# A change to a kernel

A Trainium2 kernel in raw Bass. Each change is traced through the code before it is run; then its result is given, and at the end why.

## The inputs

From the reference program:

~~~python
D_MODEL = 2048
BATCH = 1
SEQ = 512
DEPTH = 2
N_HEADS_MLA = 8
QK_NOPE_DIM = 128
QK_ROPE_DIM = 64
V_HEAD_DIM = 128
Q_LORA_RANK = 512
KV_LORA_RANK = 256
D_MLA = N_HEADS_MLA * V_HEAD_DIM
ROPE_THETA = 10000.0
Q_BLOCK = 128
POOL_WINDOWS = (2, 4, 8, 16)
N_POOL_GROUPS = 4
POOL_GROUP_DIM = 128
D_POOL = N_POOL_GROUPS * POOL_GROUP_DIM
N_CONV_HEADS = 4
CONV_HEAD_DIM = 128
D_CONV = N_CONV_HEADS * CONV_HEAD_DIM
CONV_WIDTH = 3
D_MIX = D_MLA + D_POOL + D_CONV
SPLIT_SIZES = (Q_LORA_RANK, KV_LORA_RANK, QK_ROPE_DIM, D_MLA, D_POOL, D_POOL, D_CONV, D_CONV, D_CONV, D_CONV)
D_IN_PROJ = sum(SPLIT_SIZES)
LN_EPS = 1e-5
RMS_EPS = 1e-6
DEEPNORM_ALPHA = (2 * DEPTH) ** 0.25
DEEPNORM_BETA = (8 * DEPTH) ** -0.25
DEPTH_2 = 1
D_MIX_2 = D_MODEL
WIDTH_A = D_MIX_2 // 2
WIDTH_B = D_MIX_2 - WIDTH_A
CHUNK = 128
HEADS_A = 8
DH_A = WIDTH_A // HEADS_A
HEADS_B = 16
DH_B = WIDTH_B // HEADS_B
EPS = 1e-6
D_IN = sum(SPLIT_SIZES_2)
_drawn_inputs = setup_inputs
def setup_inputs(seed=0):
    out = dict(first_inputs(seed))
    for name, value in second_inputs(seed + 1).items():
        if name != "x":
            out[name + "_2"] = value
    return out
def setup_inputs(seed=0):
    import zlib
    import numpy as np
    out = dict(_drawn_inputs(seed))
    spreads = {}
    factors = {'emb_ln_g': 4.664,
     'emb_ln_b': 4.542,
     'q_norm_g': 8.0,
     'kv_norm_g': 8.0,
     'pool_scale': 3.975,
     'b_out': 39.936,
     'ln_g': 3.599,
     'ln_b': 3.256,
     'b_ada_2': 15.752,
     'ln_v_b_2': 64.0,
     'norm_g_2': 2.765,
     'ln_v_g_2': 6.971,
     'b_s_2': 6.475}
    for name, (base, spread) in spreads.items():
        noise = np.random.default_rng([zlib.crc32(name.encode()), seed]).standard_normal(out[name].shape)
        drawn = base * np.exp(spread * noise) if base else spread * noise
        out[name] = __import__('jax').numpy.asarray(drawn.astype(out[name].dtype))
    for name, factor in factors.items():
        out[name] = (out[name] * factor).astype(out[name].dtype)
    return out
~~~

## The kernel

This version passes the check below. Parts that the changes do not touch are left out, as marked.

~~~python
import numpy as np
import concourse.bass as bass
from concourse import mybir
from concourse.alu_op_type import AluOpType as ALU
F32, F32R, BF16, I32 = mybir.dt.float32, mybir.dt.float32r, mybir.dt.bfloat16, mybir.dt.int32
ACT = mybir.ActivationFunctionType
AXX = mybir.AxisListType.X
P = 128
NT = 512
D = 2048
KT = D // P
DEPTH = 2
HEADS, NOPE, ROPE, VDIM = 8, 128, 64, 128
Q_LORA, KV_LORA = 512, 256
QB = NT // P
UNIT = 1024
SLOTS = 4
# ... lines 18 to 20 left out
LN_EPS, RMS_EPS = 1e-5, 1e-6
# ... lines 22 to 29 left out
T_Q = 34
T_KR = 38
IN_TILES = 39
EV_TILES = 38
POS_HEAD = 2 * IN_TILES
# ... lines 35 to 38 left out
B2_HEADS = 16
PAIRS = 8
DH2 = 64
A_HEADS = 8
# ... lines 43 to 49 stand in the diff
B2_UNITS = 2 * B2_STEPS
HB = DEPTH * HEADS
ADA_TILES = 3 * KT
ADA_UNITS = 2 * ADA_TILES
ADA_LAYER = ADA_UNITS // DEPTH
C_QG, C_KVG, C_PS, C_CW, C_BO, C_LG, C_LB = 0, 4, 6, 10, 22, 38, 54
LAYER_COLS = 70
E_G, E_B, E_NG, E_FG, E_BADA, E_BF = 0, 16, 32, 48, 64, 112
EXTRA_COLS = 113
SB0 = 16512
KB = 1024
OFF_XH, OFF_XL, OFF_Y, OFF_G = 0, 32 * KB, 64 * KB, 96 * KB
OFF_RAW, OFF_WH, OFF_WL = 128 * KB, 144 * KB, 160 * KB
OFF_A = 176 * KB
OFF_TAB = 195 * KB
OFF_P = 197 * KB
OFF_T = 202 * KB
# ... lines 67 to 70 left out
def build(nc, layers, extra, stream, wada, wsT, wpool, rows, cond, positions, invf, xT, outT):
    from contextlib import ExitStack
    ctx = ExitStack()
    with ctx:
# ... lines 75 to 81 left out
        def sem(name):
            return ctx.enter_context(nc.semaphore(name))
        XH = at("x_hi", [P, KT, NT], F32R, OFF_XH)
        XL = at("x_lo", [P, KT, NT], F32R, OFF_XL)
        Y = at("x_res", [P, KT, NT], F32, OFF_Y)
        G = at("mix", [P, KT, NT], F32, OFF_G)
        RAW = at("w_raw", [P, SLOTS, UNIT], F32, OFF_RAW)
        WH = at("w_hi", [P, SLOTS, UNIT], F32R, OFF_WH)
        WL = at("w_lo", [P, SLOTS, UNIT], F32R, OFF_WL)
# ... lines 91 to 104 left out
        SQ2 = at("squares2", [P, KT, NT], F32, OFF_XH)
        H32 = at("h_unshifted", [P, KT, NT], F32, OFF_XL)
        VA = at("v_a", [P, QB, WIDTH_A], F32, OFF_A)
        BN = at("bn", [P, QB, 2, 6], F32, OFF_P)
        MV = at("mean_var", [P, QB, 2], F32, OFF_P + 256)
# ... lines 110 to 115 left out
        T0 = at("tmp0", [P, NT], F32, OFF_T)
        U = at("conv_u", [P, NT + TAPS - 1], F32, OFF_P)
        Y1 = at("tmp1", [P, NT], F32, OFF_P + 2 * KB + 512)
        SB = at("shift", [P, NT], F32, OFF_A)
        CT = at("centred", [P, NT], F32, OFF_A + 2 * KB)
        SQ = at("squares", [P, NT], F32, OFF_A + 4 * KB)
# ... lines 122 to 127 stand in the diff
                               ("cols", DEPTH * LAYER_COLS, F32), ("ext_cols", EXTRA_COLS, F32),
                               ("mod_parts", ADA_UNITS, F32), ("stats", 32, F32), ("recips", 16, F32),
                               ("mod", ADA_TILES, F32), ("norm_gain", KT, F32), ("pick", 2 * B2_HEADS, F32R),
                               ("neg_pick1", P, F32R)):
            small[name] = at(name, [P, cols], dt, o)
            if name == "cols":
                assert DEPTH * LAYER_COLS >= P
                small["neg_pick0"] = at("neg_pick0", [P, P], F32R, o)
            o += -(-cols * (2 if dt == BF16 else 4) // 32) * 32
        IDN, ONES, MASK, COL, NP0, EXT, MODP, ST, RC, MOD, NG, PICK, NP1 = small.values()
        NPICK = (NP0, NP1)
        IDB = IDN[:, :].bitcast(BF16)[:, 1::2]
# ... lines 140 to 154 stand in the diff
        def col(l, c):
            return COL[:, bass.ds(l * LAYER_COLS + c, 1)]
        slot_uses = [len(range(s, LAYER_UNITS, SLOTS)) for s in range(SLOTS)]
        def unit(l, pos):
            return pos % SLOTS, l * LAYER_UNITS + pos, l * slot_uses[pos % SLOTS] + pos // SLOTS + 1
# ... lines 160 to 164 left out
        def step_units(l, s):
            if l < B2 and s >= LAYER_UNITS // 2:
# ... lines 167 to 172 stand in the diff
            l, pos, cols = step_units(l, s)
            for n in units:
                slot, before, uses = unit(l, pos + n)
                act.wait_ge(raw_in[slot], 16 * uses)
                if not (isinstance(l, int) and l == 0 and pos + n < SLOTS):
                    act.wait_ge(w_used, freed(l, pos + n))
                nc.scalar.activation(WH[:, slot, :cols[n]], RAW[:, slot, :cols[n]], ACT.Copy).then_inc(w_hi, 1)
        def split_lo(dve, l, s, units=(0, 1)):
            if l == B2 and s >= B2_STEPS:
                return
            l, pos, cols = step_units(l, s)
            for n in units:
                slot, before, uses = unit(l, pos + n)
                dve.wait_ge(w_hi, before + 1)
                nc.vector.tensor_tensor(out=WL[:, slot, :cols[n]], in0=RAW[:, slot, :cols[n]],
                                        in1=WH[:, slot, :cols[n]].bitcast(F32), op=ALU.subtract).then_inc(w_lo, 1)
        def products(out, wh, wl, xh, xl, first, last):
            nc.tensor.matmul(out, wh, xl, start=first, stop=False)
            nc.tensor.matmul(out, wl, xh, start=False, stop=False)
            return nc.tensor.matmul(out, wh, xh, start=False, stop=last)
        block = ctx.enter_context(nc.Block())
        @block.sync
        def _(sp):
            def load(l, pos):
                slot, before, uses = unit(l, pos)
                sp.dma_start(RAW[:, slot, :], stream[bass.ds(before, 1), :, :].rearrange("u p n -> p (u n)"))\
                  .then_inc(raw_in[slot], 16)
# ... lines 200 to 206 stand in the diff
            for pos in range(SLOTS):
                load(0, pos)
            def layer(l):
                for pos in range(SLOTS, LAYER_UNITS + SLOTS):
                    ll, pp = (l, pos) if pos < LAYER_UNITS else (l + 1, pos - LAYER_UNITS)
                    sp.wait_ge(w_lo, freed(ll, pp))
                    load(ll, pp)
            for l in range(DEPTH):
                layer(l)
            for pos in range(SLOTS, B2_UNITS):
                sp.wait_ge(w_lo, freed(B2, pos))
                load(B2, pos)
            for m in range(KT):
                sp.wait_ge(S["fin"], m + 1)
                sp.dma_start(outT[m], Y[:, m, :]).then_inc(S["stored"], 16)
            sp.wait_ge(S["stored"], 16 * KT)
        @block.gpsimd
        def _(pool):
# ... lines 225 to 233 stand in the diff
                                    pattern=[[-1, P]], channel_multiplier=1).then_inc(S["pool_set"], 1)
# ... lines 235 to 243 stand in the diff
                for i in range(QB):
                    pool.wait_ge(S["s_rc"], QB * h8 + i + 1)
                    pi = PR[:, poff(i):poff(i + 1)]
                    nc.gpsimd.tensor_scalar(pi, pi, ST[:, 12 + i:13 + i], None, ALU.mult).then_inc(S["p_norm"], 1)
# ... lines 248 to 253 left out
            def layer(l):
                pool.wait_ge(S["x_lo_s"], KT * (l + 1))
                pool.dma_start(WP[:, :, :], wpool[bass.ds(l, 1), :, :, :].rearrange("u p g n -> p (u g) n"))\
                    .then_inc(S["wpool_in"], 16)
                pool.dma_start(CONDB[:, :], cond.broadcast_to([P, D])).then_inc(S["cond_in"], 16)
# ... lines 259 to 280 left out
            for t in range(QB):
                pool.wait_ge(S["bn_set"], 3 * QB + 2 + t + 1)
# ... lines 283 to 295 left out
            for h in range(B2_HEADS):
                softmax_norm(HB + h)
                if h + 2 < B2_HEADS:
                    neg_pick(h + 2)
        @block.scalar
# ... lines 301 to 320 stand in the diff
            nc.scalar.activation(CS[:, :], T0[:, :], ACT.Sin).then_inc(S["cs_done"], 1)
            for s in range(2):
# ... lines 323 to 329 stand in the diff
                def evac(m, dst, func):
                    split(l, m + 2)
                    act.wait_ge(w_used, step_done(l, m))
                    return nc.scalar.activation(dst, PS[m % 2][:, :], func)
                for m in range(8):
                    evac(T_GATE + m, G[:, m, :], ACT.Silu).then_inc(S["in_ev"], 1)
                    if m == 0:
                        act.wait_ge(S["cond_in"], 16 * (l + 1))
                        nc.scalar.activation(CONDB[:, :], CONDB[:, :], ACT.Silu).then_inc(S["cond_silu"], 1)
                for j in range(GROUPS):
                    m = T_POOL + 2 * j
                    evac(m, G[:, 8 + j, :], ACT.Silu).then_inc(S["in_ev"], 1)
                    evac(m + 1, T0[:, :], ACT.Copy).then_inc(S["in_ev"], 1)
                for j in range(GROUPS):
# ... lines 344 to 347 left out
                    evac(m, T0[:, :], ACT.Copy).then_inc(S["in_ev"], 1)
# ... lines 349 to 435 left out
            def softmax_exp(hh, i, scale):
                act.wait_ge(S["s_nb"], QB * hh + i + 1)
                act.wait_ge(S["p_tr"], QB * hh)
                nc.scalar.activation(PR[:, poff(i):poff(i + 1)], PS[5 - i % 2][:, :P * (i + 1)], ACT.Exp,
                                     bias=ST[:, 4 + i:5 + i], scale=scale,
                                     accum_out=ST[:, 8 + i:9 + i]).then_inc(S["s_exp"], 1)
            def to_mix(l, k, n):
# ... lines 443 to 445 left out
                nc.scalar.activation(XH[:, k, :], G[:, k, :], ACT.Copy).then_inc(S["mix_hi"], 1)
            for l in range(DEPTH):
                layer(l)
            def rms_sd(r):
                act.wait_ge(S["r_v"], r + 1)
# ... lines 451 to 480 stand in the diff
            nc.scalar.activation(TV[0:16, :], U[0:16, 0:NT], ACT.Ln).then_inc(S["f_act"], 1)
            def q_hi(p):
                act.wait_ge(w_used, step_done(B2, T2_PAIR + 4 * p))
                act.wait_ge(S["s_mm"], QB * (HB + 2 * p))
                if p == 0:
                    act.wait_ge(S["sg_mm"], A_HEADS)
                nc.scalar.activation(QNH[:, :], PS[1][:, :], ACT.Copy, scale=Q2_SCALE).then_inc(S["qn_hi"], 1)
# ... lines 488 to 537 left out
            def mix2(k):
                if k >= 8:
                    act.wait_ge(S["pv_out"], HB + 2 * (k - 7))
                nc.scalar.activation(XH[:, k, :], G[:, k, :], ACT.Copy).then_inc(S["mix_hi"], 1)
# ... lines 542 to 554 left out
            half_split(T2_OUT + 2, 1)
            for m in range(KT):
# ... lines 557 to 563 stand in the diff
        def _(dve):
            V = nc.vector
            TT, TS, STT = V.tensor_tensor, V.tensor_scalar, V.scalar_tensor_tensor
            def split(l, s, units=(0, 1)):
                split_lo(dve, l, s, units)
                if l < B2 and 3 <= s <= T_KV + 1:
                    for n in range(ADA_LAYER * (s - 3) // (T_KV - 1), ADA_LAYER * (s - 2) // (T_KV - 1)):
                        ada(l, n)
            def ada(l, n):
                g = ADA_LAYER * l + n
                if n == 0:
                    dve.wait_ge(S["cond_silu"], l + 1)
# ... lines 576 to 582 left out
            dve.wait_ge(S["const_in"], 32)
            n = 0
            def rot(ins):
                nonlocal n
                n += 1
                ins.then_inc(S["rng"], 1)
                dve.wait_ge(S["rng"], n)
# ... lines 590 to 597 left out
            for part in (part1, part2, part3):
                rot(STT(out=posf[:, :], in0=turns[:, :], scalar=-part, in1=posf[:, :], op0=ALU.mult, op1=ALU.add))
            rot(TS(posf[:, :], posf[:, :], ST[:, 2:3], PI_BELOW, ALU.add, ALU.min))
            TS(posf[:, :], posf[:, :], -PI_BELOW, None, ALU.max).then_inc(S["ang"], 1)
            for s in range(2):
                split(0, s)
            def stat(n, k):
# ... lines 605 to 672 stand in the diff
                TT(out=src[96:128, :], in0=src[0:32, :], in1=CS[64:96, :], op=ALU.mult).then_inc(cnt, 1)
                dve.wait_ge(cnt, base + 3)
                return TR[0:ROPE, :], src[64:128, :]
            def layer(l):
                iev = lambda m: EV_TILES * l + m + 1
                def pool_group(j):
                    w = 2 << j
                    step = 32 * l + (0, 5, 12, 21)[j]
                    src = T0
                    for d in range(j + 1):
                        dst, sh = (Y1, U)[d % 2], 1 << d
                        V.tensor_copy(dst[:, 0:sh], src[:, 0:sh]).then_inc(S["pool_step"], 1)
# ... lines 685 to 690 left out
                    STT(out=z[:, w - 1:NT], in0=src[:, w - 1:NT], scalar=1.0 / w, in1=T0[:, w - 1:NT],
                        op0=ALU.mult, op1=ALU.subtract).then_inc(S["pool_step"], 1)
# ... lines 693 to 838 left out
                for m in range(KT):
                    split(l, IN_TILES + HEADS + m + 2)
                    dve.wait_ge(w_used, step_done(l, IN_TILES + HEADS + m))
                    if m == 0:
                        dve.wait_ge(S["res"], KT * (l + 1))
                    TT(out=Y[:, m, :], in0=Y[:, m, :], in1=PS[m % 2][:, :], op=ALU.add).then_inc(S["out_ev"], 1)
                    if m == 1:
                        dve.wait_ge(S["zero"], 2 * (l + 1))
                        stat(l + 1, 0)
# ... lines 848 to 854 stand in the diff
                   in1=PTH[i % 2][:, :P * (i + 1)].bitcast(F32), op=ALU.subtract).then_inc(S["pt_lo"], 1)
# ... lines 856 to 858 left out
            def recip(hh, i):
                dve.wait_ge(S["s_exp"], QB * hh + i + 1)
                V.reciprocal(ST[:, 12 + i:13 + i], ST[:, 8 + i:9 + i]).then_inc(S["s_rc"], 1)
            def row_max(hh, i, scale):
# ... lines 863 to 865 left out
                V.reduce_max(ST[:, i:i + 1], PS[5 - i % 2][:, :P * (i + 1)], axis=AXX).then_inc(S["s_max"], 1)
                dve.wait_ge(S["s_max"], QB * hh + i + 1)
                TS(ST[:, 4 + i:5 + i], ST[:, i:i + 1], -scale, None, ALU.mult).then_inc(S["s_nb"], 1)
            def to_mix(l, n):
                k = MIX_ORDER[n]
                dve.wait_ge(S["mix_hi"], KT * l + n + 1)
                TT(out=XL[:, k, :], in0=G[:, k, :], in1=XH[:, k, :].bitcast(F32), op=ALU.subtract)\
                    .then_inc(S["mix_lo"], 1)
# ... lines 874 to 885 stand in the diff
            h_lo(KT - 1)
            def va_out(j):
# ... lines 888 to 918 stand in the diff
            dve.wait_ge(S["f_step"], 1)
            TS(fe, fx, -1.0, None, ALU.mult).then_inc(S["f_step"], 1)
            dve.wait_ge(S["f_step"], 2)
            TT(out=fe, in0=fe, in1=fx, op=ALU.min).then_inc(S["f_step"], 1)
            dve.wait_ge(S["f_act"], 1)
            TS(fw, fe, 1.0, None, ALU.add).then_inc(S["f_step"], 1)
            TS(fx, fx, 0.0, None, ALU.min).then_inc(S["f_step"], 1)
            dve.wait_ge(S["f_step"], 4)
            STT(out=fe, in0=fw, scalar=-1.0, in1=fe, op0=ALU.add, op1=ALU.subtract).then_inc(S["f_step"], 1)
            dve.wait_ge(S["f_act"], 2)
            dve.wait_ge(S["f_step"], 6)
            V.reciprocal(fw, fw).then_inc(S["f_step"], 1)
            TT(out=fx, in0=fx, in1=fl, op=ALU.subtract).then_inc(S["f_step"], 1)
# ... lines 932 to 934 left out
            TT(out=fx, in0=fx, in1=fe, op=ALU.add).then_inc(S["f_step"], 1)
# ... lines 936 to 938 left out
            TS(F2[:, :], CS[:, :], 0.0, None, ALU.mult).then_inc(S["f2_set"], 1)
# ... lines 940 to 1043 left out
            for m in range(KT):
                if m:
                    split(B2, T2_OUT + m + 2)
# ... lines 1047 to 1054 stand in the diff
        @block.tensor
        def _(pe):
            mm = nc.tensor.matmul
# ... lines 1058 to 1078 stand in the diff
                    slot, before, _ = unit(l, 2 * s + half)
                    if n % 8 == 0:
                        pe.wait_ge(w_lo, before + 1)
                    if ready:
                        pe.wait_ge(ready[0], ready[1] + n + 1)
                    last = products(PS[bank][:rows, :], WH[:, slot, col0:col0 + rows], WL[:, slot, col0:col0 + rows],
                                    XH[:, k, :], XL[:, k, :], n == 0, n == KT - 1)
                    if n % 8 == 7:
                        last.then_inc(w_used, 1)
# ... lines 1088 to 1099 stand in the diff
                    if j == 0:
                        pe.wait_ge(S["wpool_in"], 16 * (l + 1))
                    mm(PS[4][:, :], WP[:, j, :], ((U, Y1)[j % 2])[:, 0:NT], start=True, stop=True)\
                        .then_inc(S["pool_mm"], 1)
                def lat_sums(q):
                    n = 2 * l + q
                    pe.wait_ge(S["sq_sum"], 4 * l + (1, 4)[q])
                    for t in range(QB):
                        last = mm(PS[5][:, t:t + 1], T0[:, t * P:(t + 1) * P], ONES[:, 0:1], start=True, stop=True)
                    last.then_inc(S["lat_mm"], 1)
                def lat_bcast(q):
                    n = 2 * l + q
                    pe.wait_ge(S["lat_dg"], QB * (n + 1))
                    for t in range(QB):
# ... lines 1114 to 1122 stand in the diff
                        lat_bcast(0)
                lat_bcast(1)
                def head_proj(h):
                    hh = HEADS * l + h
                    slot, before, _ = unit(l, POS_HEAD + 2 * h)
                    pe.wait_ge(w_lo, before + 1)
# ... lines 1129 to 1144 left out
                    slot, before, _ = unit(l, POS_HEAD + 2 * h + 1)
# ... lines 1146 to 1212 left out
            def pv(hh, i, out, vcols, v_ready):
# ... lines 1214 to 1217 left out
                for j in range(i + 1):
                    c = slice(j * P, (j + 1) * P)
                    last = products(out[:, i * P:(i + 1) * P], VSH[:, j, vcols], VSL[:, j, vcols],
                                    PTH[i % 2][:, c], PTL[i % 2][:, c], j == 0, j == i)
                last.then_inc(S["pv_mm"], 1)
            def attend(hh):
                trans(hh, 0)
                for i in range(QB):
                    if i < QB - 1:
                        trans(hh, i + 1)
# ... lines 1228 to 1239 stand in the diff
            def va_trans(j):
                pe.wait_ge(S["in2_ev"], T2_VA + j + 1)
                pe.wait_ge(S["va_ev"], max(j - 1, 0))
                buf = (T0, Y1)[j % 2]
                for t in range(QB):
                    last = nc.tensor.transpose(PS[2 + j % 2][:, t * P:(t + 1) * P], buf[:, t * P:(t + 1) * P],
                                               IDN[:, :])
                last.then_inc(S["va_tr"], 1)
            def spatial(h):
                pe.wait_ge(S["sg_v"], QB)
                pe.wait_ge(S["ws_set"], 1)
# ... lines 1251 to 1255 left out
            def scores2(hh, i):
# ... lines 1257 to 1270 left out
                mm(out, F2[r, q], pick, start=False, stop=False)
                mm(PS[bank][:, n - P:n], IDB, MASK[:, :], start=False, stop=True).then_inc(S["s_mm"], 1)
# ... lines 1273 to 1275 left out
            def v_transpose2(p):
                pe.wait_ge(S["v_out"], HB + p + 1)
                pe.wait_ge(S["v_lo"], HB + p)
# ... lines 1279 to 1292 stand in the diff
                return {0: [do(scores2, hh, 3)], 2: [do(trans, hh, 0)], 4: [do(trans, hh, 1)],
                        6: [do(pv2, hh, 0), do(trans, hh, 2)], 8: [do(pv2, hh, 1), do(trans, hh, 3)],
                        10: [do(pv2, hh, 2)], 12: [do(pv2, hh, 3)]}
            for p in range(PAIRS):
                s, a = T2_PAIR + 4 * p, HB + 2 * p
                pe.wait_ge(S["in2_ev"], T2_F + p)
                pe.wait_ge(S["v_out"], HB + p)
                tile(B2, s, 1, mid=second_half(a - 1) if p else {})
# ... lines 1301 to 1309 left out
            for m in range(KT):
                if m == 0:
                    pe.wait_ge(S["v_out"], HB + PAIRS)
                elif m == 1:
                    pe.wait_ge(S["in2_ev"], T2_F + PAIRS)
                else:
# ... lines 1316 to 1322 stand in the diff
    c = IN_COLS
    out = [c["g_mla"] + P * m for m in range(8)]
# ... lines 1325 to 1350 left out
            units += tile_units(w_out[l], P * m, order=MIX_ORDER)
    return units
# ... lines 1353 to 1359 stand in the diff
    for p in range(PAIRS):
        for part in ("q", "k", "v_b", "g_b"):
            units += tile_units(w_in, c[part] + P * p)
# ... lines 1363 to 1368 left out
def kernel(**inputs):
# ... lines 1370 to 1383 left out
    half = ROPE // 2
# ... lines 1385 to 1408 left out
~~~

## The check

Each version is built for the chip and then run in the instruction-level simulator with its race detector on. The run must end, and the outputs must be finite and agree with the reference within bounds. A version can fail by a data race, a semaphore race, a deadlock, NaN or inf, wrong values, a read of memory that it has not written, or a refusal by the build. The simulator fills memory that was never written with NaN and refuses most reads of bytes that still belong to an earlier tile.

## Change 1, to the kernel above

~~~diff
--- before.py
+++ after.py
@@ -43,7 +43,7 @@
 WIDTH_A = 1024
 B2 = DEPTH
 Q2_SCALE = DH2 ** -0.5
-T2_U, T2_GA, T2_VA, T2_F = 0, 8, 16, 24
+T2_VA, T2_U, T2_GA, T2_F = 0, 8, 16, 24
 T2_PAIR = 25
 T2_OUT = T2_PAIR + 4 * PAIRS
 B2_STEPS = T2_OUT + KT
@@ -122,6 +122,7 @@
         A1 = at("sum1", [P, NT], F32, OFF_A + 6 * KB)
         A2 = at("sum2", [P, NT], F32, OFF_A + 8 * KB)
         DG = [at("diag0", [P, QB, P], F32, OFF_A + 10 * KB), at("diag1", [P, QB, P], F32, OFF_A + 12 * KB)]
+        NBUF = (CT, SQ, A1, A2)
         small = {}
         o = OFF_SM
         for name, cols, dt in (("ident", P, F32), ("ones", P, F32), ("mask", P, BF16),
@@ -140,15 +141,16 @@
         PS = [ctx.enter_context(nc.psum_tensor(f"bank{i}", [P, NT], F32)) for i in range(8)]
         raw_in = [sem(f"raw_in{s}") for s in range(SLOTS)]
         w_hi, w_lo, w_used = sem("w_hi_s"), sem("w_lo_s"), sem("w_used")
-        names = ("const_in xt_in cols_in wpool_in cond_in ada_in0 ada_in1 pool_set ang rng dve_set cs_done "
+        xt_in = [sem(f"xt_in{g}") for g in range(KT // 2)]
+        names = ("const_in cols_in wpool_in cond_in ada_in0 ada_in1 pool_set ang rng dve_set cs_done "
                  "in_ev conv_ready pool_step pool_mm pool_ev conv_step conv_ev ada_done "
                  "sq_done sq_sum lat_mm lat_v lat_sd lat_ri lat_dg lat_bc lat_n lat_hi lat_lo "
                  "proj kn_hi kn_lo v_out v_tr v_hi v_lo qn_hi qn_lo rope_k rope_q qr_hi krh krl "
                  "s_mm s_max s_nb s_exp s_rc p_norm p_tr pt_hi pt_lo pv_mm pv_out "
                  "mix_hi mix_lo out_ev res "
                  "sh_mm sh_b zero ct c_sq sum1 sum2 st_mm st_v st_sd st_ri dg_m dg_r bc_m bc_r sh_tot "
-                 "n_sub n_mul n_x x_hi_s x_lo_s stored "
-                 "cond_silu mod_set r_sq r_sum r_mm r_v r_sd r_ri r_dg r_bc h_mul rows_in ws_set "
+                 "n_sub n_mul n_x x_lo_s stored "
+                 "emb_mm emb_v emb_sd h_hi cond_silu mod_set r_sq r_sum r_mm r_v r_sd r_ri r_dg r_bc h_mul rows_in ws_set "
                  "in2_ev ga_ev va_tr va_ev bn_set sg_sd sg_mul sg_v sg_mm sg_tmp sg_out "
                  "f_step f_act f2_hi f2_set npick out2_ev fin").split()
         S = {n: sem(n) for n in names}
@@ -167,6 +169,8 @@
                 l, s = l + 1, s - LAYER_UNITS // 2
             cols = HEAD_COLS if l < B2 and IN_TILES <= s < IN_TILES + HEADS else (UNIT, UNIT)
             return l, 2 * s, cols
+        def norm_uses(n, k):
+            return 2 * KT * n + 2 * k + 2 if n < DEPTH else 2 * KT * n + k + 1
         def split_hi(act, l, s, units=(0, 1)):
             if l == B2 and s >= B2_STEPS:
                 return
@@ -200,7 +204,7 @@
             sp.dma_start(CS[:, :].bitcast(I32), positions.broadcast_to([P, NT])).then_inc(S["const_in"], 16)
             sp.dma_start(ST[:, 0:3], invf).then_inc(S["const_in"], 16)
             for k in range(KT):
-                sp.dma_start(Y[:, k, :], xT[k]).then_inc(S["xt_in"], 16)
+                sp.dma_start(Y[:, k, :], xT[k]).then_inc(xt_in[k // 2], 16)
                 if k == 0:
                     sp.dma_start(EXT[:, :], extra).then_inc(S["cols_in"], 16)
                     sp.dma_start(COL[:, :], layers).then_inc(S["cols_in"], 16)
@@ -225,9 +229,7 @@
             nc.gpsimd.memset(IDN[:, :], 0.0).then_inc(S["pool_set"], 1)
             nc.gpsimd.memset(MASK[:, :], 0.0).then_inc(S["pool_set"], 1)
             nc.gpsimd.memset(ONES[:, :], 1.0).then_inc(S["pool_set"], 1)
-            nc.gpsimd.memset(A1[:, :], 0.0).then_inc(S["pool_set"], 1)
-            nc.gpsimd.memset(A2[:, :], 0.0).then_inc(S["pool_set"], 1)
-            pool.wait_ge(S["pool_set"], 5)
+            pool.wait_ge(S["pool_set"], 3)
             nc.gpsimd.affine_select(out=IDN[:, :], in_=IDN[:, :], compare_op=ALU.not_equal, fill=1.0, base=0,
                                     pattern=[[-1, P]], channel_multiplier=1).then_inc(S["pool_set"], 1)
             nc.gpsimd.affine_select(out=MASK[:, :], in_=MASK[:, :], compare_op=ALU.is_ge, fill=MASKED, base=0,
@@ -235,9 +237,9 @@
             def normalise_sub(n):
                 pool.wait_ge(S["sh_tot"], n + 1)
                 for k in range(KT):
-                    buf = (CT, SQ)[k % 2]
-                    if k >= 2:
-                        pool.wait_ge(S["n_x"], KT * n + k - 1)
+                    buf = NBUF[k % 4]
+                    if k >= 4:
+                        pool.wait_ge(S["n_x"], norm_uses(n, k - 4))
                     nc.gpsimd.tensor_tensor(out=buf[:, :], in0=Y[:, k, :], in1=SB[:, :], op=ALU.subtract)\
                         .then_inc(S["n_sub"], 1)
             def softmax_norm(h8):
@@ -301,20 +303,31 @@
         def _(act):
             def stat_square(n, k):
                 act.wait_ge(S["ct"], KT * n + k + 1)
-                act.wait_ge(S["sum2"], KT * n + k)
+                act.wait_ge(S["sum2"], KT * (n - 1) + k)
                 nc.scalar.activation(SQ[:, :], CT[:, :], ACT.Square).then_inc(S["c_sq"], 1)
             def stat_shift(n):
                 act.wait_ge(S["sh_mm"], n + 1)
                 nc.scalar.activation(SB[:, :], PS[2][:, :], ACT.Copy, scale=1.0 / P).then_inc(S["sh_b"], 1)
             def norm_end(n):
-                act.wait_ge(S["st_v"], 4 * n + 4)
-                nc.scalar.activation(ST[:, 24:28], ST[:, 20:24], ACT.Sqrt).then_inc(S["st_sd"], 1)
+                if n:
+                    act.wait_ge(S["st_v"], 4 * n)
+                    nc.scalar.activation(ST[:, 24:28], ST[:, 20:24], ACT.Sqrt).then_inc(S["st_sd"], 1)
                 for k in range(KT):
-                    act.wait_ge(S["n_x"], KT * n + k + 1)
+                    buf = NBUF[k % 4]
+                    gain, offset = norm_cols(n, k)
+                    act.wait_ge(S["n_mul"], KT * n + k + 1)
+                    nc.scalar.activation(Y[:, k, :], buf[:, :], ACT.Identity, bias=offset, scale=gain)\
+                        .then_inc(S["n_x"], 1)
                     if n == DEPTH:
+                        act.wait_ge(S["n_x"], norm_uses(n, k))
                         nc.scalar.activation(SQ2[:, k, :], Y[:, k, :], ACT.Square).then_inc(S["r_sq"], 1)
-                        continue
-                    nc.scalar.activation(XH[:, k, :], Y[:, k, :], ACT.Copy).then_inc(S["x_hi_s"], 1)
+                    else:
+                        nc.scalar.activation(XH[:, k, :], buf[:, :], ACT.Identity, bias=offset, scale=gain)\
+                            .then_inc(S["n_x"], 1)
+            def norm_cols(n, k):
+                if n == 0:
+                    return EXT[:, E_G + k:E_G + k + 1], EXT[:, E_B + k:E_B + k + 1]
+                return col(n - 1, C_LG + k), col(n - 1, C_LB + k)
             def split(l, s, units=(0, 1)):
                 split_hi(act, l, s, units)
             act.wait_ge(S["ang"], 1)
@@ -323,7 +336,10 @@
                 split(0, s)
             stat_shift(0)
             for k in range(KT):
-                stat_square(0, k)
+                act.wait_ge(S["ct"], k + 1)
+                nc.scalar.activation(SQ2[:, k, :], Y[:, k, :], ACT.Square).then_inc(S["c_sq"], 1)
+            act.wait_ge(S["emb_v"], 4)
+            nc.scalar.activation(A2[:, :], A2[:, :], ACT.Sqrt).then_inc(S["emb_sd"], 1)
             norm_end(0)
             def layer(l):
                 ev = lambda m: EV_TILES * l + m
@@ -451,30 +467,30 @@
                 nc.scalar.activation(ST[:, 24:28], ST[:, 20:24], ACT.Sqrt).then_inc(S["r_sd"], 1)
             def half_split(s, n):
                 split_hi(act, B2, s, (n,))
-            rms_sd(0)
+            act.wait_ge(S["r_v"], 1)
+            nc.scalar.activation(A2[:, :], A2[:, :], ACT.Sqrt).then_inc(S["r_sd"], 1)
             for k in range(KT):
                 act.wait_ge(S["h_mul"], k + 1)
                 nc.scalar.activation(XH[:, k, :], H32[:, k, :], ACT.Identity, bias=MOD[:, k:k + 1])\
-                    .then_inc(S["x_hi_s"], 1)
+                    .then_inc(S["h_hi"], 1)
             for s in range(T2_F):
                 j = s % 8
                 split(B2, s + 2)
                 act.wait_ge(w_used, step_done(B2, s))
-                if s < T2_GA:
+                if s < T2_U:
+                    if j >= 2:
+                        act.wait_ge(S["va_tr"], j - 1)
+                    nc.scalar.activation((T0, Y1)[j % 2][:, :], PS[s % 2][:, :], ACT.Gelu).then_inc(S["in2_ev"], 1)
+                elif s < T2_GA:
                     nc.scalar.activation(G[:, j, :], PS[s % 2][:, :], ACT.Gelu).then_inc(S["in2_ev"], 1)
-                elif s < T2_VA:
+                else:
                     if j >= 2:
                         act.wait_ge(S["ga_ev"], j - 1)
                     nc.scalar.activation((T0, Y1)[j % 2][:, :], PS[s % 2][:, :], ACT.Silu).then_inc(S["in2_ev"], 1)
-                else:
-                    if j < 2:
-                        act.wait_ge(S["ga_ev"], 7 + j)
-                    else:
-                        act.wait_ge(S["va_tr"], j - 1)
-                    nc.scalar.activation((T0, Y1)[j % 2][:, :], PS[s % 2][:, :], ACT.Gelu).then_inc(S["in2_ev"], 1)
+                if s == T2_U:
+                    act.wait_ge(S["bn_set"], 3 * QB + 1)
+                    nc.scalar.activation(ST[:, 24:28], ST[:, 20:24], ACT.Sqrt).then_inc(S["sg_sd"], 1)
             split(B2, T2_F + 2)
-            act.wait_ge(S["bn_set"], 3 * QB + 1)
-            nc.scalar.activation(ST[:, 24:28], ST[:, 20:24], ACT.Sqrt).then_inc(S["sg_sd"], 1)
             act.wait_ge(S["f_step"], 3)
             nc.scalar.activation(Y1[0:16, :], Y1[0:16, :], ACT.Exp).then_inc(S["f_act"], 1)
             act.wait_ge(S["f_step"], 4)
@@ -557,7 +573,7 @@
                 if m:
                     split(B2, T2_OUT + m + 2)
                 act.wait_ge(S["out2_ev"], m + 1)
-                act.wait_ge(S["r_sum"], KT + m)
+                act.wait_ge(S["r_sum"], m)
                 nc.scalar.activation(SQ[:, :], Y[:, m, :], ACT.Square).then_inc(S["r_sq"], 1)
             rms_sd(1)
         @block.vector
@@ -605,68 +621,83 @@
                 if k == 0:
                     dve.wait_ge(S["sh_b"], n + 1)
                 dve.wait_ge(S["c_sq"], KT * n + k)
-                dve.wait_ge(S["sum1"], KT * n + k)
+                dve.wait_ge(S["sum1"], KT * (n - 1) + k)
                 TT(out=CT[:, :], in0=Y[:, k, :], in1=SB[:, :], op=ALU.subtract).then_inc(S["ct"], 1)
                 dve.wait_ge(S["ct"], KT * n + k + 1)
                 TT(out=A1[:, :], in0=A1[:, :], in1=CT[:, :], op=ALU.add).then_inc(S["sum1"], 1)
                 dve.wait_ge(S["c_sq"], KT * n + k + 1)
-                dve.wait_ge(S["sum2"], KT * n + k)
+                dve.wait_ge(S["sum2"], KT * (n - 1) + k)
                 TT(out=A2[:, :], in0=A2[:, :], in1=SQ[:, :], op=ALU.add).then_inc(S["sum2"], 1)
-            def rms_sum(r, k, sq):
-                dve.wait_ge(S["r_sq"], KT * r + k + 1)
+            def rms_sum(k):
+                dve.wait_ge(S["r_sq"], KT + k + 1)
                 if k == 0:
-                    V.tensor_copy(A1[:, :], sq).then_inc(S["r_sum"], 1)
+                    V.tensor_copy(A1[:, :], SQ[:, :]).then_inc(S["r_sum"], 1)
                 else:
-                    dve.wait_ge(S["r_sum"], KT * r + k)
-                    TT(out=A1[:, :], in0=A1[:, :], in1=sq, op=ALU.add).then_inc(S["r_sum"], 1)
-            def rms_end(r):
-                dve.wait_ge(S["r_mm"], r + 1)
+                    dve.wait_ge(S["r_sum"], k)
+                    TT(out=A1[:, :], in0=A1[:, :], in1=SQ[:, :], op=ALU.add).then_inc(S["r_sum"], 1)
+            def rms_end():
+                dve.wait_ge(S["r_mm"], 2)
                 TS(ST[:, 20:24], PS[3][:, 0:4], 1.0 / D, RMS_EPS, ALU.mult, ALU.add).then_inc(S["r_v"], 1)
-                dve.wait_ge(S["r_sd"], r + 1)
+                dve.wait_ge(S["r_sd"], 2)
                 V.reciprocal(ST[:, 28:32], ST[:, 24:28]).then_inc(S["r_ri"], 1)
-                dve.wait_ge(S["r_ri"], r + 1)
+                dve.wait_ge(S["r_ri"], 2)
                 for t in range(QB):
                     TS(DG[1][:, t, :], IDN[:, :], ST[:, 28 + t:29 + t], None, ALU.mult).then_inc(S["r_dg"], 1)
-                dve.wait_ge(S["r_bc"], r + 1)
-            def norm_end(n, gcol, bcol):
-                dve.wait_ge(S["st_mm"], n + 1)
+                dve.wait_ge(S["r_bc"], 1)
+            def emb_end():
+                dve.wait_ge(S["emb_mm"], 1)
+                TS(SB[:, :], PS[3][:, :], 1.0 / D, None, ALU.mult).then_inc(S["emb_v"], 1)
+                dve.wait_ge(S["emb_v"], 1)
+                TT(out=A1[:, :], in0=SB[:, :], in1=SB[:, :], op=ALU.mult).then_inc(S["emb_v"], 1)
+                dve.wait_ge(S["emb_v"], 2)
+                STT(out=A2[:, :], in0=PS[7][:, :], scalar=1.0 / D, in1=A1[:, :], op0=ALU.mult, op1=ALU.subtract)\
+                    .then_inc(S["emb_v"], 1)
+                dve.wait_ge(S["emb_v"], 3)
+                TS(A2[:, :], A2[:, :], LN_EPS, None, ALU.add).then_inc(S["emb_v"], 1)
+                dve.wait_ge(S["emb_sd"], 1)
+                V.reciprocal(PS[7][:, :], A2[:, :]).then_inc(S["sh_tot"], 1)
+                dve.wait_ge(S["sh_tot"], 1)
+            def norm_end(n):
+                dve.wait_ge(S["st_mm"], n)
                 TS(ST[:, 16:24], PS[3][:, 0:8], 1.0 / D, None, ALU.mult).then_inc(S["st_v"], 1)
-                dve.wait_ge(S["st_v"], 4 * n + 1)
+                dve.wait_ge(S["st_v"], 4 * n - 3)
+                TT(out=ST[:, 28:32], in0=ST[:, 16:20], in1=ST[:, 16:20], op=ALU.mult).then_inc(S["st_v"], 1)
+                dve.wait_ge(S["st_v"], 4 * n - 2)
+                TT(out=ST[:, 20:24], in0=ST[:, 20:24], in1=ST[:, 28:32], op=ALU.subtract).then_inc(S["st_v"], 1)
+                dve.wait_ge(S["st_v"], 4 * n - 1)
+                TS(ST[:, 20:24], ST[:, 20:24], LN_EPS, None, ALU.add).then_inc(S["st_v"], 1)
                 for t in range(QB):
                     TS(DG[0][:, t, :], IDN[:, :], ST[:, 16 + t:17 + t], None, ALU.mult).then_inc(S["dg_m"], 1)
-                TT(out=ST[:, 28:32], in0=ST[:, 16:20], in1=ST[:, 16:20], op=ALU.mult).then_inc(S["st_v"], 1)
-                dve.wait_ge(S["st_v"], 4 * n + 2)
-                TT(out=ST[:, 20:24], in0=ST[:, 20:24], in1=ST[:, 28:32], op=ALU.subtract).then_inc(S["st_v"], 1)
-                dve.wait_ge(S["st_v"], 4 * n + 3)
-                TS(ST[:, 20:24], ST[:, 20:24], LN_EPS, None, ALU.add).then_inc(S["st_v"], 1)
-                dve.wait_ge(S["st_sd"], n + 1)
+                dve.wait_ge(S["st_sd"], n)
                 V.reciprocal(ST[:, 28:32], ST[:, 24:28]).then_inc(S["st_ri"], 1)
-                dve.wait_ge(S["st_ri"], n + 1)
+                dve.wait_ge(S["st_ri"], n)
                 for t in range(QB):
                     TS(DG[1][:, t, :], IDN[:, :], ST[:, 28 + t:29 + t], None, ALU.mult).then_inc(S["dg_r"], 1)
-                dve.wait_ge(S["bc_m"], n + 1)
+                dve.wait_ge(S["bc_m"], n)
                 TT(out=SB[:, :], in0=SB[:, :], in1=PS[2][:, :], op=ALU.add).then_inc(S["sh_tot"], 1)
-                dve.wait_ge(S["bc_r"], n + 1)
+                dve.wait_ge(S["bc_r"], n)
+            def normalise(n):
                 def lo(k):
-                    dve.wait_ge(S["x_hi_s"], KT * n + k + 1)
+                    dve.wait_ge(S["n_x"], norm_uses(n, k))
                     TT(out=XL[:, k, :], in0=Y[:, k, :], in1=XH[:, k, :].bitcast(F32), op=ALU.subtract)\
                         .then_inc(S["x_lo_s"], 1)
-                behind = lo if n < DEPTH else lambda k: rms_sum(0, k, SQ2[:, k, :])
                 for k in range(KT):
-                    buf = (CT, SQ)[k % 2]
+                    buf = NBUF[k % 4]
                     dve.wait_ge(S["n_sub"], KT * n + k + 1)
                     TT(out=buf[:, :], in0=buf[:, :], in1=PS[7][:, :], op=ALU.mult).then_inc(S["n_mul"], 1)
-                    if k:
-                        behind(k - 1)
-                    dve.wait_ge(S["n_mul"], KT * n + k + 1)
-                    TS(Y[:, k, :], buf[:, :], gcol(k), bcol(k), ALU.mult, ALU.add).then_inc(S["n_x"], 1)
-                behind(KT - 1)
-            dve.wait_ge(S["xt_in"], 16 * KT)
-            dve.wait_ge(S["pool_set"], 7)
+                    if k >= 2 and n < DEPTH:
+                        lo(k - 2)
+                if n < DEPTH:
+                    lo(KT - 2)
+                    lo(KT - 1)
+            dve.wait_ge(S["sh_b"], 1)
+            for k in range(KT):
+                dve.wait_ge(xt_in[k // 2], 32)
+                TT(out=Y[:, k, :], in0=Y[:, k, :], in1=SB[:, :], op=ALU.subtract).then_inc(S["ct"], 1)
+            dve.wait_ge(S["pool_set"], 5)
             dve.wait_ge(S["cols_in"], 32)
-            for k in range(KT):
-                stat(0, k)
-            norm_end(0, lambda k: EXT[:, E_G + k:E_G + k + 1], lambda k: EXT[:, E_B + k:E_B + k + 1])
+            emb_end()
+            normalise(0)
             def rope(src, cnt, base):
                 TT(out=TR[0:ROPE, :], in0=src[0:ROPE, :], in1=CS[0:ROPE, :], op=ALU.mult).then_inc(cnt, 1)
                 TT(out=src[64:96, :], in0=src[32:64, :], in1=CS[96:128, :], op=ALU.mult).then_inc(cnt, 1)
@@ -848,7 +879,8 @@
                     if m >= 1:
                         dve.wait_ge(S["out_ev"], KT * l + m + 1)
                         stat(l + 1, m)
-                norm_end(l + 1, lambda k: col(l, C_LG + k), lambda k: col(l, C_LB + k))
+                norm_end(l + 1)
+                normalise(l + 1)
             def pt_lo(hh, i):
                 dve.wait_ge(S["pt_hi"], QB * hh + i + 1)
                 TT(out=PTL[i % 2][:, :P * (i + 1)], in0=PS[6 + i % 2][:, :P * (i + 1)],
@@ -874,12 +906,16 @@
             for l in range(DEPTH):
                 layer(l)
             def h_lo(k):
-                dve.wait_ge(S["x_hi_s"], KT * DEPTH + k + 1)
+                dve.wait_ge(S["h_hi"], k + 1)
                 STT(out=XL[:, k, :], in0=H32[:, k, :], scalar=MOD[:, k:k + 1], in1=XH[:, k, :].bitcast(F32),
                     op0=ALU.add, op1=ALU.subtract).then_inc(S["x_lo_s"], 1)
-            rms_end(0)
+            dve.wait_ge(S["r_mm"], 1)
+            TS(A2[:, :], PS[6][:, :], 1.0 / D, RMS_EPS, ALU.mult, ALU.add).then_inc(S["r_v"], 1)
+            dve.wait_ge(S["r_sd"], 1)
+            V.reciprocal(A2[:, :], A2[:, :]).then_inc(S["r_ri"], 1)
+            dve.wait_ge(S["r_ri"], 1)
             for k in range(KT):
-                STT(out=H32[:, k, :], in0=Y[:, k, :], scalar=NG[:, k:k + 1], in1=PS[7][:, :], op0=ALU.mult,
+                STT(out=H32[:, k, :], in0=Y[:, k, :], scalar=NG[:, k:k + 1], in1=A2[:, :], op0=ALU.mult,
                     op1=ALU.mult).then_inc(S["h_mul"], 1)
                 if k:
                     h_lo(k - 1)
@@ -888,31 +924,37 @@
                 dve.wait_ge(S["va_tr"], j + 1)
                 V.tensor_copy(VA[:, :, j * P:(j + 1) * P], PS[2 + j % 2][:, :].rearrange("p (t d) -> p t d", t=QB))\
                     .then_inc(S["va_ev"], 1)
+            def va_norm():
+                dve.wait_ge(S["va_ev"], A_HEADS)
+                for t in range(QB):
+                    for c in range(2):
+                        V.bn_stats(BN[:, t, c, :], VA[:, t, c * NT:(c + 1) * NT]).then_inc(S["bn_set"], 1)
+                dve.wait_ge(S["bn_set"], 2 * QB)
+                for t in range(QB):
+                    V.bn_aggr(MV[:, t, :], BN[:, t, :, :]).then_inc(S["bn_set"], 1)
+                dve.wait_ge(S["bn_set"], 3 * QB)
+                TS(ST[:, 20:24], MV[:, :, 1], RMS_EPS, None, ALU.add).then_inc(S["bn_set"], 1)
+                split(B2, T2_U + 3)
+                dve.wait_ge(S["sg_sd"], 1)
+                V.reciprocal(ST[:, 28:32], ST[:, 24:28]).then_inc(S["bn_set"], 1)
+                dve.wait_ge(S["bn_set"], 3 * QB + 2)
+                for t in range(QB):
+                    TS(VA[:, t, :], VA[:, t, :], MV[:, t, 0:1], ST[:, 28 + t:29 + t], ALU.subtract, ALU.mult)\
+                        .then_inc(S["bn_set"], 1)
             for s in range(T2_F):
-                split(B2, s + 2)
+                if s != T2_U + 1:
+                    split(B2, s + 2)
                 j = s % 8
-                if T2_GA <= s < T2_VA:
+                if s == 2:
+                    va_out(0)
+                if 2 <= s <= T2_U:
+                    va_out(s - 1)
+                if s == T2_U:
+                    va_norm()
+                if s >= T2_GA:
                     dve.wait_ge(S["in2_ev"], s + 1)
                     TT(out=G[:, j, :], in0=G[:, j, :], in1=(T0, Y1)[j % 2][:, :], op=ALU.mult).then_inc(S["ga_ev"], 1)
-                elif s > T2_VA:
-                    va_out(j - 1)
             split(B2, T2_F + 2)
-            va_out(7)
-            dve.wait_ge(S["va_ev"], A_HEADS)
-            for t in range(QB):
-                for c in range(2):
-                    V.bn_stats(BN[:, t, c, :], VA[:, t, c * NT:(c + 1) * NT]).then_inc(S["bn_set"], 1)
-            dve.wait_ge(S["bn_set"], 2 * QB)
-            for t in range(QB):
-                V.bn_aggr(MV[:, t, :], BN[:, t, :, :]).then_inc(S["bn_set"], 1)
-            dve.wait_ge(S["bn_set"], 3 * QB)
-            TS(ST[:, 20:24], MV[:, :, 1], RMS_EPS, None, ALU.add).then_inc(S["bn_set"], 1)
-            dve.wait_ge(S["sg_sd"], 1)
-            V.reciprocal(ST[:, 28:32], ST[:, 24:28]).then_inc(S["bn_set"], 1)
-            dve.wait_ge(S["bn_set"], 3 * QB + 2)
-            for t in range(QB):
-                TS(VA[:, t, :], VA[:, t, :], MV[:, t, 0:1], ST[:, 28 + t:29 + t], ALU.subtract, ALU.mult)\
-                    .then_inc(S["bn_set"], 1)
             fx, fe, fw, fl = T0[0:16, :], Y1[0:16, :], U[0:16, 0:NT], TV[0:16, :]
             dve.wait_ge(w_used, step_done(B2, T2_F))
             TS(fx, PS[6][0:16, :], EXT[0:16, E_BF:E_BF + 1], None, ALU.add).then_inc(S["f_step"], 1)
@@ -1047,8 +1089,8 @@
                 dve.wait_ge(w_used, step_done(B2, T2_OUT + m))
                 STT(out=Y[:, m, :], in0=PS[(T2_OUT + m) % 2][:, :], scalar=MOD[:, 2 * KT + m:2 * KT + m + 1],
                     in1=Y[:, m, :], op0=ALU.mult, op1=ALU.add).then_inc(S["out2_ev"], 1)
-                rms_sum(1, m, SQ[:, :])
-            rms_end(1)
+                rms_sum(m)
+            rms_end()
             for k in range(KT):
                 STT(out=Y[:, k, :], in0=Y[:, k, :], scalar=EXT[:, E_FG + k:E_FG + k + 1], in1=PS[7][:, :],
                     op0=ALU.mult, op1=ALU.mult).then_inc(S["fin"], 1)
@@ -1058,21 +1100,26 @@
             def column_sums(n):
                 mm(PS[2][:, :], ONES[:, :], Y[:, 0, :], start=True, stop=True).then_inc(S["sh_mm"], 1)
             def norm_sums(n):
-                pe.wait_ge(S["sum2"], KT * (n + 1))
+                pe.wait_ge(S["sum2"], KT * n)
                 for a, acc in enumerate((A1, A2)):
                     for t in range(QB):
                         last = mm(PS[3][:, QB * a + t:QB * a + t + 1], acc[:, t * P:(t + 1) * P], ONES[:, 0:1],
                                   start=True, stop=True)
                 last.then_inc(S["st_mm"], 1)
                 for dg, s, bank, out in ((DG[0], S["dg_m"], 2, S["bc_m"]), (DG[1], S["dg_r"], 7, S["bc_r"])):
-                    pe.wait_ge(s, QB * (n + 1))
+                    pe.wait_ge(s, QB * n)
                     for t in range(QB):
                         last = mm(PS[bank][:, t * P:(t + 1) * P], ONES[:, :], dg[:, t, :], start=True, stop=True)
                     last.then_inc(out, 1)
-            pe.wait_ge(S["pool_set"], 7)
-            pe.wait_ge(S["xt_in"], 16 * KT)
+            pe.wait_ge(S["pool_set"], 5)
+            pe.wait_ge(xt_in[0], 32)
             column_sums(0)
-            norm_sums(0)
+            for k in range(KT):
+                pe.wait_ge(S["ct"], k + 1)
+                mm(PS[3][:, :], ONES[:, :], Y[:, k, :], start=k == 0, stop=k == KT - 1)
+                pe.wait_ge(S["c_sq"], k + 1)
+                last = mm(PS[7][:, :], ONES[:, :], SQ2[:, k, :], start=k == 0, stop=k == KT - 1)
+            last.then_inc(S["emb_mm"], 1)
             def tile(l, s, bank, ready=None, order=range(KT), rows=P, mid={}):
                 for n, k in enumerate(order):
                     half, col0 = n // 8, (n % 8) * P
@@ -1088,12 +1135,25 @@
                     for work in mid.get(n, ()):
                         work()
                 return last
+            def first_tiles(l):
+                for k in range(KT):
+                    half, col0 = k // 8, (k % 8) * P
+                    if k % 8 == 0:
+                        pe.wait_ge(w_lo, unit(l, 2 + half)[1] + 1)
+                    pe.wait_ge(S["x_lo_s"], KT * l + k + 1)
+                    for t in range(2):
+                        slot = unit(l, 2 * t + half)[0]
+                        last = products(PS[t][:, :], WH[:, slot, col0:col0 + P], WL[:, slot, col0:col0 + P],
+                                        XH[:, k, :], XL[:, k, :], k == 0, k == KT - 1)
+                        if k == KT - 1:
+                            last.then_inc(w_used, 1 + t)
+                    if k == 7:
+                        last.then_inc(w_used, 1)
             def layer(l):
-                ready = (S["x_lo_s"], KT * l)
-                def in_tile(m, ready=None, mid={}):
-                    if m >= 2 and m < T_KR:
+                def in_tile(m, mid={}):
+                    if m < T_KR:
                         pe.wait_ge(S["in_ev"], EV_TILES * l + m - 1)
-                    tile(l, m, m % 2 if m < T_KR else 7, ready, rows=P if m < T_KR else ROPE, mid=mid)
+                    tile(l, m, m % 2 if m < T_KR else 7, rows=P if m < T_KR else ROPE, mid=mid)
                 def pool_mm(j):
                     pe.wait_ge(S["pool_step"], 32 * l + (5, 12, 21, 32)[j])
                     pe.wait_ge(S["pool_ev"], GROUPS * l + j)
@@ -1114,9 +1174,9 @@
                         last = mm(PS[6][:, t * P:(t + 1) * P], ONES[:, :], T0[:, t * P:(t + 1) * P],
                                   start=True, stop=True)
                     last.then_inc(S["lat_bc"], 1)
-                for m in range(IN_TILES):
-                    in_tile(m, ready if m == 0 else None,
-                            {T_Q: {7: [lambda: lat_sums(0)]}, T_KR: {7: [lambda: lat_sums(1)]}}.get(m, {}))
+                first_tiles(l)
+                for m in range(2, IN_TILES):
+                    in_tile(m, {T_Q: {7: [lambda: lat_sums(0)]}, T_KR: {7: [lambda: lat_sums(1)]}}.get(m, {}))
                     if m in (10, 12, 14, 16):
                         pool_mm((m - 10) // 2)
                     if m == T_Q:
@@ -1228,12 +1288,12 @@
                     pv(hh, i, PS[4], slice(0, VDIM), hh + 1)
             for l in range(DEPTH):
                 layer(l)
-            def rms_sums(r):
-                pe.wait_ge(S["r_sum"], KT * (r + 1))
+            def rms_sums():
+                pe.wait_ge(S["r_sum"], KT)
                 for t in range(QB):
                     last = mm(PS[3][:, t:t + 1], A1[:, t * P:(t + 1) * P], ONES[:, 0:1], start=True, stop=True)
                 last.then_inc(S["r_mm"], 1)
-                pe.wait_ge(S["r_dg"], QB * (r + 1))
+                pe.wait_ge(S["r_dg"], QB)
                 for t in range(QB):
                     last = mm(PS[7][:, t * P:(t + 1) * P], ONES[:, :], DG[1][:, t, :], start=True, stop=True)
                 last.then_inc(S["r_bc"], 1)
@@ -1279,14 +1339,16 @@
                 for t in range(QB):
                     last = nc.tensor.transpose(PS[3][:, t * P:(t + 1) * P], TV[:, t * P:(t + 1) * P], IDN[:, :])
                 last.then_inc(S["v_tr"], 1)
-            rms_sums(0)
-            ready = (S["x_lo_s"], KT * DEPTH)
-            for s in range(T2_F):
-                if s >= 2:
-                    pe.wait_ge(S["in2_ev"], s - 1)
-                tile(B2, s, s % 2, ready if s == 0 else None,
-                     mid={5: [lambda: va_trans(s - 1 - T2_VA)]} if s > T2_VA else {})
-            tile(B2, T2_F, 6, rows=B2_HEADS, mid={5: [lambda: va_trans(7)]})
+            for k in range(KT):
+                pe.wait_ge(S["r_sq"], k + 1)
+                last = mm(PS[6][:, :], ONES[:, :], SQ2[:, k, :], start=k == 0, stop=k == KT - 1)
+            last.then_inc(S["r_mm"], 1)
+            first_tiles(B2)
+            for s in range(2, T2_F):
+                pe.wait_ge(S["in2_ev"], s - 1)
+                tile(B2, s, s % 2, mid={1: [lambda: va_trans(0)] if s == 2 else [],
+                                        5: [lambda: va_trans(s - 1)] if s <= T2_U else []})
+            tile(B2, T2_F, 6, rows=B2_HEADS)
             def do(f, *x):
                 return lambda: f(*x)
             def second_half(hh):
@@ -1316,7 +1378,7 @@
                     pe.wait_ge(S["out2_ev"], m - 1)
                 tile(B2, T2_OUT + m, (T2_OUT + m) % 2, (S["mix_lo"], KT * DEPTH) if m == 0 else None,
                      mid=second_half(HB + B2_HEADS - 1) if m == 0 else {})
-            rms_sums(1)
+            rms_sums()
 IN_COLS = {"q": 0, "kv": 512, "kr": 768, "g_mla": 832, "p_in": 1856, "g_pool": 2368,
            "c_h": 2880, "c_b": 3392, "c_c": 3904, "g_conv": 4416}
 def in_tiles():
@@ -1353,7 +1415,7 @@
 def pack_stream_2(w_in, w_out):
     c = IN_COLS_2
     units = []
-    for part in ("u", "g_a", "v"):
+    for part in ("v", "u", "g_a"):
         for m in range(8):
             units += tile_units(w_in, c[part] + P * m)
     units += tile_units(w_in, c["f"], B2_HEADS)
~~~

### Trace

1. Hunks, in order.
- T2 constants: B2 order becomes v (0-7), u (8-15), g_a (16-23), f at 24.
- `NBUF = (CT, SQ, A1, A2)`, four rotating 2 KB buffers in OFF_A.
- Semaphores: eight `xt_in[g]`; `emb_*` and `h_hi` added, `x_hi_s` removed.
- `norm_uses`: thresholds on `n_x`, now raised by ScalarE.
- sync: each pair of x loads has its own semaphore.
- gpsimd: A1/A2 memsets gone, `pool_set` totals 5; `normalise_sub` rotates four buffers.
- scalar: `norm_end` applies gain and offset, writes Y and XH; embedding squares go to SQ2; B2 loop reordered.
- vector: `stat` counts shifted; `emb_end`, `normalise`, `va_norm`; the first RMS uses A2.
- tensor: embedding sums in PS[3]/PS[7]; `first_tiles` interleaves two tiles; RMS sum in PS[6]; `va_trans` moved.
- packing: v, u, g_a, matching the constants.

2. Embedding inputs. Each `xt_in[k // 2]` gets two DMAs of 16, and every waiter asks for 32, the full count of both, so no partial count is trusted. PE waits `pool_set` 5: three memsets and two selects give exactly 5. `column_sums(0)` reads Y[:,0] after `xt_in[0]` reaches 32. Does VectorE's in-place `Y -= SB` overtake that read? It waits `sh_b` 1, raised after `sh_mm` 1. No.

3. Embedding statistics. k=0: `ct` 1, square into SQ2[0], `c_sq` 1, matmuls into PS[3] and PS[7]. k=15 ends with `emb_mm` on the last matmul; the TensorE page of the Trainium skill says matmuls complete in program order, so both banks are finished. `emb_end`: SB = mean of the shifted Y, A1 = SB², A2 = PS[7]/D − A1 + eps, sqrt on ScalarE after `emb_v` 4, then `V.reciprocal(PS[7], A2)`. The PSUM write is fp32 and legal, and PE does nothing on bank 7 then. Each dependent VectorE read waits `emb_v` 1, 2, 3 or `emb_sd`. Y stays shifted, so Y − SB is correctly centred without adding the shift back.

4. Is A1 or A2 read unwritten now that the memsets are gone? For n=0 `emb_end` writes both before reading. For n≥1, `stat(l+1, 0)` follows `dve.wait_ge(S["zero"], 2 * (l + 1))`. The zeroing itself is in omitted pool lines; the visible start of pool's `layer` waits `x_lo_s` KT*(l+1), which comes after normalisation l has finished with both.

5. Shifted counts. `ct` and `c_sq` still rise 16 in the embedding, so they keep KT*n. `sum1`/`sum2` do not, hence KT*(n-1). At n=1, k=0: waits 0; k=15: 15; `norm_sums(1)` waits 16. `st_v` at n=1: 1, 2, 3, and ScalarE 4; n=2: 5, 6, 7, 8. `st_mm`, `st_sd`, `st_ri`, `bc_m`, `bc_r` wait n, `dg_*` wait 4n. `sh_tot` has one from the embedding, so pool's n+1 holds.

6. Rotation, n=0. k=0..3 go to CT, SQ, A1, A2. A2's last reader is the reciprocal that raises `sh_tot`. k=4 reuses CT after `norm_uses(0,0)`=2: ScalarE's Y and XH activations of k=0 are both done. k=15 waits norm_uses(0,11)=24. For n=2: base 64, k=4 waits 65, one activation on the buffer. Totals 32+32+16 agree. `lo(k)` waits the same number, then reads Y and XH. Cycle? `lo(k-2)` follows multiply k; ScalarE needs only `n_mul` k-1 there; pool needs `n_x` for k-4. No cycle. EXT columns reach ScalarE through VectorE's `cols_in` wait and `emb_v`.

7. XH over SQ2 at n=0: PE's SQ2 reads precede `emb_mm`, then `emb_v`, then ScalarE. Closed. At n=2 the squares follow `n_x`, and PE's XH reads ended before `st_mm`.

8. `first_tiles`: k=0 waits `w_lo` for unit 2, count base+3, covering units 0 and 2; k=8 waits base+4. `w_used`: +1 after k=7's second tile, +1 after tile 0 at k=15, +2 after tile 1. Values 1, 2, 4: count 1 frees unit 0, 2 frees unit 1, 4 frees 2 and 3; never early. Step 0 done at 2, step 1 at 4. Are units 2 and 3 split beforehand? For l=0 by the loop over s in 0, 1; later by the output loop's `split(..., m + 2)` at m=14, 15. The two groups are in different banks, so `first_mm` in one leaves the other's bits. Tile 2 then waits `in_ev` +1.

9. First RMS. PE sums SQ2 into PS[6] as `r_sq` reaches 1..16. A2 is overwritten after `r_mm`; its last reader was ScalarE at k=15, before `r_sq` 16. `r_v` 1, `r_sd` 1, `r_ri` 1. Second pass: `r_v` 2, `r_sd` 2, `r_ri` 2, `r_mm` 2; `r_sum`, `r_dg`, `r_bc` start from zero, and waits KT, QB, 1 match. `rms_sum(m)` waits `r_sq` 17+m, ScalarE `r_sum` m.

10. VA lies over A2. `va_out(0)` follows `h_lo(15)`, which waits `h_hi` 16 and hence `h_mul` 16, so all A2 reads are over.

11. B2 schedule. Tile 2: `va_trans(0)` at n=1 needs `in2_ev` 1, `va_trans(1)` at n=5 needs 2. ScalarE's step 1 splits units 6, 7, needing `w_used` 4 relative, already given. Tile 3: `va_trans(2)` needs `in2_ev` 3 and `va_ev` 1; both need tile 2 finished, which it is. Tile 8: `va_trans(7)` needs `in2_ev` 8 and `va_ev` 6; VectorE's trip 7 gives 7. Banks 2 and 3: `va_trans(j)` waits `va_ev` j-1, i.e. copy j-2, the same bank.

12. Does s=8 deadlock? ScalarE waits `bn_set` 13 after its evacuation. VectorE: split(10), `va_out(7)`, 8+4+1=13, then split(11), which needs ScalarE's trip 9. That follows the sqrt and tile 9, whose weights were split at trip 7. Trip 9's split on VectorE is skipped, so order stays 10, 11, 12. Then `sg_sd`, and `bn_set` 14..18 as pool expects.

13. T0/Y1 reuse at s=16, 17 carries no `va_tr` wait. Can g_a overwrite before transposes 6 and 7 read? ScalarE's `bn_set` 13 came after `va_out(7)`, which waited `va_tr` 8. Ordered. j=2 waits `ga_ev` 1. G[j] from s=8+j is covered by `in2_ev` s+1.

14. After the loop VectorE writes fx=T0, which it read itself at s=22. Write after read on one engine: the Trainium skill calls VectorE a strict FIFO whose next op does not start until the pipe empties; its stale-data warning is for read after write. Several instructions also intervene. fe=Y1 waits `f_step` 1. PS[6] for the f tile was read before `r_v` 1.

15. Omitted: the pool lines after the `bn_set` wait, which also write neg_pick0 over the columns ScalarE now reads, the addresses of the row and w_s tiles, and any unseen wait on `pool_set` or `n_x`. No verdict rests on them.

16. No printed line yields a fault. The riskiest new access is ScalarE's g_a write to T0/Y1 without a transpose wait, closed by `act.wait_ge(S["bn_set"], 3 * QB + 1)`. The forecast is a pass, with the omitted lines as residual risk.

Verdict before the run: it passes the check (chance of passing: 82 in 100).

### Result

The version failed with a data race.

~~~text
RaceCondition: Single-core race (core 0)
WRITE(tmp0_83) without proper synchronization with prior op READ(tmp0_83) which is DVE instruction #1370, but this WRITE is only synchronized with DVE instructions through #1369.
Prior Instruction I-7433 : DVE TensorTensor wait:S[in2_ev]>=23 out=[dt.float32@mix_52_set+3072:[[8192, 128], [1, 512]]] in=[dt.float32@mix_52_set+3072:[[8192, 128], [1, 512]], dt.float32@tmp0_83_set:[[512, 128], [1, 512]]] op=AluOpType.mult  update:S[ga_ev]++1
Current Instruction I-7445 : DVE TensorScalarPtr wait:S[w_used]>=302 out=[dt.float32@tmp0_83_set:[[512, 16], [1, 512]]] in=[dt.float32@bank6_set:[[512, 16], [1, 512]], dt.float32@ext_cols_98_set+112:[[113, 16], [1, 1]]] op0=AluOpType.add reverse0=False op1=AluOpType.bypass reverse1=False apply_transpose=False is_tensor_scalar_addr=False is_scalar_tensor_tensor=False is_tensor_tensor_scan=False negate_second_output=False  update:S[f_step]++1
~~~

## Trying a fix

The message pairs VectorE's write of `tmp0`, `TS(fx, PS[6]...)`, with its own read #1370, the g_a product of s = 22, which waited `in2_ev` 23. The write waits only `w_used` 302, the end of the f tile. That tile needs `w_lo` of step 24, split in trip 22 just before the product, hence ordering only through #1369. The waits of trip 23 do not help: ScalarE's last g_a write waited `ga_ev` 6. The change set it off with `T2_VA, T2_U, T2_GA, T2_F`: before, the v tiles followed g_a and ScalarE waited `ga_ev` 7 and 8. A repair has to supply a completion wait for both last products, raised to `ga_ev` 8. Before `fx` it also covers the read of Y1 and the writes of G.

~~~diff
--- before.py
+++ after.py
@@ -956,4 +956,5 @@
                     TT(out=G[:, j, :], in0=G[:, j, :], in1=(T0, Y1)[j % 2][:, :], op=ALU.mult).then_inc(S["ga_ev"], 1)
             split(B2, T2_F + 2)
+            dve.wait_ge(S["ga_ev"], A_HEADS)
             fx, fe, fw, fl = T0[0:16, :], Y1[0:16, :], U[0:16, 0:NT], TV[0:16, :]
             dve.wait_ge(w_used, step_done(B2, T2_F))
~~~

The eight products s = 16 to 23 each raise `ga_ev` once, so the wait for 8 is reached and completes the T0 and Y1 readers before `fx` and `fe` are written. All eight increments precede the wait on VectorE and need nothing after it, so no deadlock arises. No space changes. The remaining risk is a second fault hidden behind this one, likely in the left-out spatial gating or in the pool's write of `neg_pick0` over `COL`. Chance of passing: 77 in 100.

The patched version passed the check.

The run confirms that the wait on `ga_ev` closes the race and that no second fault lay behind it; the patched version was not run on a chip. The patch cures the fault for the check and gives up no part of the change. "A repair has to supply a completion wait for both last products" asks too much: `ga_ev` 7 covers T0, and `f_step` 1 already orders Y1. The forecast's remaining risk was a guess at left-out lines.

## Why change 1 failed

The rule comes from the message: program order on VectorE does not count as synchronization for this write after read. A chain of semaphores or an explicit drain must cover the reader. Before the change that chain ran from ScalarE's `ga_ev` waits through `in2_ev` and TensorE's transposes to VectorE's waits on `va_tr`.

A chip is likely unharmed (not run): the Trainium skill's PSUM and TensorE pages call VectorE strict FIFO, and five VectorE instructions stand between read and write.

On a chip. Only the checker objects to this; by the code and the pages no harm to the result on a chip follows (not run).

The trace in hindsight. Step 14 reached the exact pair, "fx=T0, which it read itself at s=22", and closed it on FIFO order and pipe drain. It assumed that the race detector credits an engine's own order for a write after read. It also left out the VectorE page's caveat that "A next op that is not held starts earlier".

The printed code hinted otherwise: VectorE waits on its own counters again and again, and the old ScalarE branch had `act.wait_ge(S["ga_ev"], 7 + j)`, which the diff removes. Step 13 checked that ScalarE's new g_a writes come after the transposes, that its write at j=2 waits `ga_ev` 1, and that G is ready, and no step asked what the removed wait had ordered, which included this VectorE write. The write to `fe` was rightly passed: `f_step` 1 comes after the s=23 multiply on the same engine. Step 16 then wrongly held that no printed line yields a fault, and ranked another access as riskiest.

To carry over. When a reorder of phases removes a wait, list every later write to those buffers that was ordered through it, same-engine writes included, and follow a semaphore from the last reader to each: this race detector does not accept VectorE's issue order for a write after read.
